# Two-layer conditioned transformer trunk with pooling, attention and gated recurrence

A Trainium2 kernel in Tile, and a series of changes to it. Each change is traced through the code, then its result is given.

Each layer computes normalised features `self.h`, projects them, runs a pooling, a recurrence and an attention branch, joins the three through gated `merge` passes and ends with an output projection and a feed-forward part. The projection weights that `load_w` and `vproj` load are split into `hi` and `lo` F32R tiles, and `mm3` sums three products per tile into PSUM. Generators in `self.fq` hold the first two merges and the early gates, and `fill` issues a piece of them, paced by `PACE`, between the steps of the recurrence (the first merge) and of attention (the second merge and the early gates). TensorE runs in code order under `manual_schedule`, while other engines' ready work may be reordered, and the scheduler adds all waits and hands out slots per tag. PSUM is divided into four banks for `pa` and four that `banks` assigns as two wide accumulators, four narrow ones, or three narrow ones and `pv`.

## The inputs

The reference program's inputs, by name, type and shape:

~~~text
x: float32 [1, 512, 1024]
c: float32 [1, 1024]
ctx: float32 [1, 256, 1024]
c_ctx: float32 [1024]
w_ada: float32 [2, 1024, 6144]
b_ada: float32 [2, 6144]
norm1_w: float32 [2, 1024]
w_in: float32 [2, 1024, 5376]
pool_w: float32 [2, 4, 64, 64]
pool_scale: float32 [2, 256]
q_norm_w: float32 [2, 64]
k_norm_w: float32 [2, 64]
hg_lb_logits: float32 [2, 2, 256]
hg_norm_w: float32 [2, 64]
w_branch_pool: float32 [2, 256, 1024]
w_branch_attn: float32 [2, 512, 1024]
w_branch_hg: float32 [2, 256, 1024]
w_out: float32 [2, 1024, 1024]
norm2_w: float32 [2, 1024]
w_ffn_in: float32 [2, 1024, 5632]
w_ffn_out: float32 [2, 2816, 1024]
~~~

## The kernel

This version passes the check below. Parts that the changes do not touch are left out, as marked.

~~~python
from collections import deque
from contextlib import ExitStack
from itertools import chain
import numpy as np
import concourse.bass as bass
import concourse.tile as tile
from concourse import mybir
from concourse._compat import with_exitstack
F32 = mybir.dt.float32
F32R = mybir.dt.float32r
U8 = mybir.dt.uint8
AF = mybir.ActivationFunctionType
ALU = mybir.AluOpType
AX = mybir.AxisListType
P = 128
D = 1024
KD = D // P
LC = 256
LX = 512
T = LC + LX
DEPTH = 2
EPS = 1e-6
NCH = T // P
DFF = 2816
NJ = DFF // P
JG = ((0, 8), (8, 7), (15, 7))
LEVELS = (1, 2, 4, 8, 16, 32, 64)
WINDOWS = (2, 4, 8, 16)
PADW = 800
PC0, PX0 = 8, 280
NB_ADA = 48
VECW = 48 + 8 + 8 + 2 + 1 + 1 + 1
O_B, O_N1, O_N2, O_PS, O_QN, O_KN, O_HN = 0, 48, 56, 64, 66, 67, 68
O_LB = DEPTH * VECW
PACE = {'hn': 3.5, 'gap': (6.4, 10.2), 'hg': (2.9, 2.6), 'att': (2.6, 1.8), 'head': (2.0, 1.0), 'last': (1.5, 0.6), 'tail': (7.0, 5.0)}
class Trunk:
    def __init__(self, ctx, tc, a):
        self.ctx, self.tc, self.nc, self.a = ctx, tc, tc.nc, a
        self.uid = 0
        self.fq = deque()
        self.side = deque()
        self.credit = 0.0
        self.ahead = 0
        self.pooled = []
        self.pend, self.after = iter(()), lambda: None
    def nm(self, s):
        self.uid += 1
        return f"{s}_{self.uid}"
    def t(self, pool, shape, dt, tag, bufs=None):
        kw = {} if bufs is None else {"bufs": bufs}
        return pool.tile(list(shape), dt, tag=tag, name=self.nm(tag), **kw)
    def pool(self, name, bufs=1, side=None):
        return self.tc.tile_pool(name=name, bufs=bufs, side=side)
    def queue(self, g):
        self.fq.append(g)
        return g
    def fill(self, us):
        self.side_step()
        self.credit += us
        while self.credit > 0 and self.fq:
            try:
                self.credit -= next(self.fq[0])
            except StopIteration:
                self.fq.popleft()
        self.credit = min(self.credit, 0.0)
    def side_step(self, all=False):
        while self.side:
            try:
                next(self.side[0])
                if not all:
                    return
            except StopIteration:
                self.side.popleft()
    def finish(self, g=None):
        while self.fq and (g is None or g in self.fq):
            for _ in self.fq[0]:
                pass
            self.fq.popleft()
        self.credit = 0.0
    @staticmethod
    def now(g):
        try:
            while True:
                next(g)
        except StopIteration as e:
            return e.value
    def setup(self):
        nc, tc, ctx = self.nc, self.tc, self.ctx
        self.cp = ctx.enter_context(self.pool("const"))
        self.hp = ctx.enter_context(self.pool("h"))
        self.wp = ctx.enter_context(self.pool("w", bufs=3))
        self.pa = ctx.enter_context(tc.tile_pool(name="pa", bufs=4, space=bass.MemoryType.PSUM))
        self.pgs = ctx.enter_context(ExitStack())
        self.banks(True)
        self.dp = ctx.enter_context(tc.tile_pool(name="dr", bufs=1, space=bass.MemoryType.DRAM))
        cp = self.cp
        self.cact = self.t(cp, [P, KD, 32], F32, "cact")
        nc.sync.dma_start(out=self.cact, in_=self.a["cT"])
        nc.scalar.activation(self.cact, self.cact, AF.Silu)
        self.vec = self.t(cp, [P, DEPTH * VECW + 8], F32, "vec")
        nc.gpsimd.dma_start(out=self.vec, in_=self.a["vecs"])
        cm = self.t(cp, [P, 3, P], F32, "cm")
        nc.gpsimd.dma_start(out=cm, in_=self.a["cmat"])
        self.ident, self.onesd, self.blk = cm[:, 0, :], cm[:, 1, :], cm[:, 2, :]
        self.rope = self.t(cp, [P, 2, LX], F32, "rope")
        self.masks = self.t(cp, [P, 7, P], U8, "masks")
        self.misc = self.t(cp, [P, 40], F32, "misc")
        nc.gpsimd.dma_start(out=self.misc, in_=self.a["misc"])
        self.edge = self.misc[:, 0:32].rearrange("p (t e c) -> p t e c", t=2, e=2)
        self.invw = self.misc[:, 32:34]
# ... lines 111 to 131 left out
    def v(self, l, off, n):
        return self.vec[:, l * VECW + off:l * VECW + off + n]
# ... lines 134 to 158 left out
    def mod_add(self, l, f0, n, src, nv):
        b = self.v(l, O_B, 48)[:, f0:f0 + n].unsqueeze(2).to_broadcast([P, n, nv])
        self.nc.vector.tensor_tensor(out=self.mod[l][:, f0:f0 + n, 0:nv], in0=src, in1=b, op=ALU.add)
    def mod_derive(self, l, f0, n, nv):
        i, d0 = f0 // 8, f0 % 8
        m = self.mod[l][:, f0:f0 + n, 0:nv]
        if i in (1, 4):
            w = self.v(l, O_N1 if i == 1 else O_N2, 8)[:, d0:d0 + n].unsqueeze(2).to_broadcast([P, n, nv])
            self.nc.vector.scalar_tensor_tensor(out=self.A[l][i // 4][:, d0:d0 + n, 0:nv], in0=m, scalar=1.0, in1=w, op0=ALU.add, op1=ALU.mult)
        if i == 2:
            self.nc.vector.tensor_scalar(out=self.g1h[l][:, d0:d0 + n, 0:nv], in0=m, scalar1=0.5, scalar2=0.0, op0=ALU.mult, op1=ALU.add)
    def ada_rows(self, pool, l):
# ... lines 171 to 175 left out
        for f in range(NB_ADA):
# ... lines 177 to 186 left out
            yield
    def with_ada(self, g):
        i = 0
        while True:
            try:
                yield next(g)
            except StopIteration as e:
                return e.value
            if i % 2 == 0:
                yield next(self.ada, 0.0)
            i += 1
    def load_w(self, src, shape, pool=None, tag=""):
        nc = self.nc
        pool = pool or self.wp
        with self.tc.high_priority(self.ahead):
            raw = self.t(self.wp, shape, F32, "raw", bufs=2)
            nc.sync.dma_start(out=raw, in_=src)
            hi = self.t(pool, shape, F32R, tag + "hi")
            nc.scalar.copy(hi, raw)
            lo = self.t(pool, shape, F32R, tag + "lo")
            nc.vector.tensor_sub(lo, raw, hi.bitcast(F32))
        return hi, lo
    def banks(self, wide, pv=False):
        self.pgs.close()
        n = 2 if wide else 3 if pv else 4
        self.pg = self.pgs.enter_context(self.tc.tile_pool(name=self.nm("pg"), bufs=n, space=bass.MemoryType.PSUM))
        if pv:
            self.pv = self.pgs.enter_context(self.tc.tile_pool(name=self.nm("pv"), bufs=1, space=bass.MemoryType.PSUM))
        self.wide = wide
    def segs(self, full):
        return ((0, LC), (LC, T)) if full else ((LC, T),)
    def acc(self, segs):
        if self.wide:
            c0 = segs[0][0]
            return Acc([(c0, T, self.t(self.pg, [P, 1024], F32, "g")[:, 256 + c0:])])
        return Acc([(s0, s1, self.t(self.pg, [P, 512], F32, "g")[:, 0:s1 - s0]) for s0, s1 in segs])
    def mm3(self, ps, whi, wlo, xhi, xlo, segs, first, last):
        nc = self.nc
        for i, (w, x) in enumerate(((whi, xhi), (wlo, xhi), (whi, xlo))):
            for s0, s1 in segs:
                nc.tensor.matmul(ps.part(s0, s1), w, x[:, s0:s1], start=(first and i == 0), stop=(last and i == 2))
    def product(self, w, xs, nk, segs, take=None):
        ps = None
        for part in (segs,) if self.wide or take is None else [(x,) for x in segs]:
            ps = self.acc(part)
            for kk in range(nk):
                self.mm3(ps, w[0][kk], w[1][kk], xs[0][kk], xs[1][kk], part, kk == 0, kk == nk - 1)
                yield 3 * sum(s1 - s0 for s0, s1 in part) / 2370.0
            for x in ps if take is not None else ():
                take(*x)
        return ps
    def gemm_h(self, w, segs, take=None):
        return self.product([[x[:, kk, :] for kk in range(KD)] for x in w], self.h, KD, segs, take)
    def split(self, hi, lo, src):
        self.nc.scalar.copy(hi, src)
        self.nc.vector.tensor_sub(lo, src, hi.bitcast(F32))
    def rsqrt(self, out, ps, tmp, eng=None):
        nc = self.nc
        eng = eng or nc.vector
        nc.scalar.activation(out, ps, AF.Abs_reciprocal_sqrt, bias=self.eps)
        eng.scalar_tensor_tensor(out=tmp, in0=ps, scalar=EPS, in1=out, op0=ALU.add, op1=ALU.mult)
        eng.scalar_tensor_tensor(out=tmp, in0=tmp, scalar=-0.5, in1=out, op0=ALU.mult, op1=ALU.mult)
        eng.scalar_tensor_tensor(out=out, in0=tmp, scalar=1.5, in1=out, op0=ALU.add, op1=ALU.mult)
    def new_h(self):
        self.h = [[self.t(self.hp, [P, T], F32R, f"h{i}{d}") for d in range(KD)] for i in range(2)]
    def norm(self, x, A, B, g0, g1, pool, nb=4, order=range(KD)):
        nc = self.nc
        n = g1 - g0
        acc = self.t(pool, [P, n], F32, "nacc")
        for d in order:
            if d == order[0]:
                nc.scalar.activation(acc, x[d][:, g0:g1], AF.Square)
            else:
                sq = self.t(pool, [P, n], F32, "nsq", bufs=nb)
                nc.scalar.activation(sq, x[d][:, g0:g1], AF.Square)
                nc.vector.tensor_add(acc, acc, sq)
        yield
        parts = [(s0, s1) for s0, s1 in ((g0, min(g1, LC)), (max(g0, LC), g1)) if s1 > s0]
        r = self.t(pool, [P, n], F32, "nr")
        for s0, s1 in parts:
            ps = self.t(self.pa, [P, 512], F32, "att")
            o = slice(s0 - g0, s1 - g0)
            nc.tensor.matmul(ps[:, :s1 - s0], self.onesd, acc[:, o], start=True, stop=True)
            tmp = self.t(pool, [P, s1 - s0], F32, "nsq", bufs=nb)
            self.rsqrt(r[:, o], ps[:, :s1 - s0], tmp)
        yield
        hi, lo = self.h
        for d in range(KD):
            if d > 0 and d % 2 == 0:
                yield
            for s0, s1 in parts:
                v = 1 if s1 <= LC else 0
                tm = self.t(pool, [P, s1 - s0], F32, "nsq", bufs=nb)
                nc.vector.scalar_tensor_tensor(out=tm, in0=x[d][:, s0:s1], scalar=A[:, d, v:v + 1], in1=r[:, s0 - g0:s1 - g0], op0=ALU.mult, op1=ALU.mult)
                nc.scalar.activation(hi[d][:, s0:s1], tm, AF.Identity, bias=B[:, d, v:v + 1])
                nc.vector.scalar_tensor_tensor(out=lo[d][:, s0:s1], in0=tm, scalar=B[:, d, v:v + 1], in1=hi[d][:, s0:s1].bitcast(F32), op0=ALU.add, op1=ALU.subtract)
    def headnorm(self, dst, src, c0, w, scratch):
        nc = self.nc
        sq = scratch(0)
        nc.scalar.activation(sq[:, c0:], src[:, c0:], AF.Square)
        self.fill(PACE['hn'])
        r = scratch(1)
        for s0, s1 in self.segs(c0 == 0):
            ps = self.t(self.pa, [P, 512], F32, "att")
            n = s1 - s0
            nc.tensor.matmul(ps[:, :n], self.blk, sq[:, s0:s1], start=True, stop=True)
            self.rsqrt(r[:, s0:s1], ps[:, :n], sq[:, s0:s1])
        nc.vector.scalar_tensor_tensor(out=dst[:, c0:], in0=src[:, c0:], scalar=w, in1=r[:, c0:], op0=ALU.mult, op1=ALU.mult)
    def rope_lat(self, q, scratch):
        nc = self.nc
        sh = scratch(0)
        nc.vector.stream_shuffle(sh[:, LC:], q[:, LC:], [i ^ 16 for i in range(32)])
        nc.vector.tensor_mul(sh[:, LC:], sh[:, LC:], self.rope[:, 1])
        nc.vector.tensor_mul(q[:, LC:], q[:, LC:], self.rope[:, 0])
        nc.vector.tensor_add(q[:, LC:], q[:, LC:], sh[:, LC:])
    def vproj(self, l, ws, side):
        nc = self.nc
        with self.pool("vw", side=side) as vp:
            hi = self.t(vp, [P, KD, 384], F32R, "vhi")
            lo = self.t(vp, [P, KD, 384], F32R, "vlo")
            for i in range(3):
                raw = self.t(self.wp, [P, KD, P], F32, "raw", bufs=2)
                with self.tc.high_priority(self.ahead):
                    nc.sync.dma_start(out=raw, in_=ws[i])
                    s = slice(i * P, i * P + P)
                    nc.scalar.copy(hi[:, :, s], raw)
                    nc.vector.tensor_sub(lo[:, :, s], raw, hi[:, :, s].bitcast(F32))
            for tt in (2, 3, 4, 5, 0, 1):
                ps = self.t(self.pa, [P, 512], F32, "att")
                c = slice(tt * P, tt * P + P)
                for kk in range(KD):
                    for i, (x, w) in enumerate(((0, hi), (0, lo), (1, hi))):
                        nc.tensor.matmul(ps[:, :384], self.h[x][kk][:, c], w[:, kk, :], start=(kk == 0 and i == 0), stop=(kk == KD - 1 and i == 2))
                for _ in self.pend:
                    pass
                nc.scalar.copy(self.Vt[:, tt, :], ps[:, 0:256])
                nc.scalar.copy(self.Vv[:, tt, :], ps[:, 256:384])
# ... lines 324 to 337 left out
    def hgrn(self, l, p, kkq, full, hp, bo):
# ... lines 339 to 341 left out
        F = PACE['hg'][l]
# ... lines 343 to 351 left out
        AT = self.t(hp, [P, 2, NCH, P], F32, "AT")
        def plain(X):
            return lambda ph, c: X[ph, c * P:(c + 1) * P]
        def pick(X, s0, n, h, ph=slice(0, P)):
            a = X[ph, 0, s0:s0 + n]
            return bass.AP(a.tensor, a.offset, [a.ap[0], (2 * h, n // (2 * h)), (T + h, 2), (1, h)])
# ... lines 358 to 372 left out
        K = self.t(hp, [P, T], F32, "K")
# ... lines 374 to 381 left out
        for li, h in enumerate(LEVELS):
# ... lines 383 to 385 left out
            def upd(X, e, s0, b):
                x = X[:, s0:].rearrange("p (n e h) -> p n e h", e=2, h=h)[:, :, e, :]
                n0 = s0 // (2 * h)
                nc.vector.tensor_tensor(out=x, in0=x, in1=b[:, n0:].unsqueeze(2).to_broadcast([P, nb - n0, h]), op=ALU.mult)
            def grow():
                upd(k[:, 0], 0, 0, two[:, 0, :, 1])
                upd(k[:, 1], 1, 0, two[:, 1, :, 0])
                upd(qq[:, 1], 1, c0, two[:, 0, :, 0])
                upd(qq[:, 0], 0, c0, two[:, 1, :, 1])
                nc.vector.tensor_mul(nxt, two[:, :, :, 0], two[:, :, :, 1])
            mk = self.masks[:, li, :].unsqueeze(1)
            K = self.t(hp, [P, T], F32, "K")
# ... lines 398 to 461 left out
    def windows(self, t, u, a2, a4, b, full, segs, pool):
# ... lines 463 to 481 left out
        for ph, s in halves:
            for (s0, s1), o in segs:
# ... lines 484 to 487 left out
                yield
    def poolout(self, t, bo):
        nc = self.nc
        t, u, sc, segs = self.pooled.pop(0)
        self.side_step(True)
        yield 1.3
        for (s0, s1), o in segs:
            m = s1 - s0
            pt = self.t(self.pa, [P, 512], F32, "att")
            nc.tensor.matmul(pt[:, :m], self.poolw[:, t, :], u[:, o:o + m], start=True, stop=True)
            nc.scalar.activation(bo[0][t][:, s0:s1], pt[:, :m], AF.Copy, scale=sc)
            nc.vector.scalar_tensor_tensor(out=bo[1][t][:, s0:s1], in0=pt[:, :m], scalar=sc, in1=bo[0][t][:, s0:s1].bitcast(F32), op0=ALU.mult, op1=ALU.subtract)
    def attn_setup(self, ap):
        nc = self.nc
        self.qs2 = [[self.t(ap, [P, T], F32R, f"qs2{i}{o}") for o in range(2)] for i in range(2)]
        self.kl = [[self.t(ap, [P, T], F32R, f"kl{kv}{o}") for o in range(2)] for kv in range(2)]
        for o in range(2):
            pl = slice(64 - 64 * o, 128 - 64 * o)
            for i in range(2):
                nc.gpsimd.memset(self.kl[i][o][pl, :].bitcast(F32), 1.0)
                nc.gpsimd.memset(self.qs2[i][o][pl, :].bitcast(F32), 0.0)
        self.m2 = self.t(ap, [P, 2, 32], F32, "m2")
        nc.gpsimd.memset(self.m2, 0.0)
        self.kv = [None, None]
    def attn_kv(self, kv, k, ap):
        nc = self.nc
        ko = slice(64 * kv, 64 * kv + 64)
        khh = self.t(ap, [P, T], F32R, f"khh{kv}")
        for o in (kv, 1 - kv):
            nc.scalar.copy(khh[64 * o:64 * o + 64, :], k[ko, :])
        for o in (kv, 1 - kv):
            nc.vector.tensor_sub(self.kl[kv][o][64 * o:64 * o + 64, :], k[ko, :], khh[ko, :].bitcast(F32))
        self.kv[kv] = khh
# ... lines 521 to 558 left out
    def attn_rows(self, p, full):
        nc = self.nc
        c0 = 0 if full else LC
        q0 = c0 // P
        n, nr = NCH - q0, 2 * NCH
        pt = self.t(self.pa, [P, P], F32, "att")
        nc.tensor.transpose(pt[:64, :], self.m2.rearrange("p a b -> p (a b)"), self.ident)
        for o in range(2):
            b, r = 64 - 64 * o, 32 * o
            nc.vector.tensor_tensor(out=self.qs2[p % 2][o][b:b + nr, c0:].rearrange("p (a b) -> p a b", b=P), in0=pt[r:r + nr].unsqueeze(1).to_broadcast([nr, n, P]), in1=self.mneg[r:r + nr, q0:].unsqueeze(2).to_broadcast([nr, n, P]), op=ALU.mult)
        return self.head[0]
    def attn_pv(self, p, s, full, ap, oun, sm, hooks):
        nc = self.nc
        kv = p // 2
        khh, kl, s2 = self.kv[kv], self.kl[kv], self.qs2[p % 2]
        vs = slice(64 * kv, 64 * kv + 64)
        jobs = [(LC, T, (sk,)) for sk in range(NCH)]
        if full:
            jobs.append((0, LC, (0, 1)))
        es, pvs = {}, {}
        tot = self.t(ap, [P, 2, LX], F32, "tot")
        def score(i):
            s0, s1, sks = jobs[i]
            n = s1 - s0
            e = es[i] = self.t(ap, [P, 2, 512], F32, "e", bufs=3)
            for o in range(2):
                pst = self.t(self.pa, [P, 512], F32, "att")
                for u, sk in enumerate(sks):
                    kc = slice(sk * P, (sk + 1) * P)
                    nc.tensor.matmul(pst[:, u * n:(u + 1) * n], khh[:, kc], s[o][:, s0:s1], start=True, stop=False)
                    nc.tensor.matmul(pst[:, u * n:(u + 1) * n], kl[o][:, kc], s2[o][:, s0:s1], start=False, stop=True)
                nc.scalar.activation(e[:, o, :], pst, AF.Exp, scale=0.125)
            if s0 > 0 and i > 0:
                nc.vector.tensor_add(tot, es[0] if i == 1 else tot, e)
        def pair(out, w, i, n, start, stop):
            for u, sk in enumerate(jobs[i][2]):
                for o in range(2):
                    nc.tensor.matmul(out[64 * o:64 * o + 64, :n], w(sk), es[i][:, o, u * n:(u + 1) * n], start=(start and u == 0), stop=(stop and u == len(jobs[i][2]) - 1))
        def value(i):
            s0, s1, sks = jobs[i]
            n = s1 - s0
            if s0 not in pvs:
                pvs[s0] = self.t(self.pv, [P, 512], F32, "pv")
            pv = pvs[s0]
            last = sks[-1] == (1 if s0 == 0 else NCH - 1)
            pair(pv, lambda sk: self.Vv[:, sk, vs], i, n, sks[0] == 0, last)
            if last:
                nc.scalar.copy(oun.get()[:, s0:s1], pv[:, :n])
            if s0 == 0:
                ps = self.t(self.pa, [P, 512], F32, "att")
                pair(ps, lambda sk: self.onesd[:, 0:64], i, n, True, True)
                nc.scalar.copy(sm.get()[:, s0:s1], ps[:, :n])
        score(0)
        hooks(0, 0)
        hooks(0, 1)
        score(1)
        for i in range(len(jobs)):
            hooks(i + 1, 0)
            value(i)
            hooks(i + 1, 1)
            if i + 2 < len(jobs):
                score(i + 2)
        return tot
    def attention(self, l, k, qproj, full, ap, bo):
        c0 = 0 if full else LC
        F, FH, FL = PACE['att'][l], PACE['head'][l], PACE['last'][l]
        q = self.now(qproj(0))
        self.attn_kv(0, k, ap)
        self.fill(6.0)
        nxt = self.attn_max(0, q, full, ap)
        next(nxt)
        q = self.now(qproj(1))
        for _ in nxt:
            self.fill(0.6)
        self.fill(3.0)
        s = self.attn_rows(0, full)
        self.fill(3.0)
        late = iter(())
        for p in range(4):
            nxt = self.attn_max(p + 1, q, full, ap) if p < 3 else None
            hi, lo = bo[0][p], bo[1][p]
            oun = Lazy(lambda: self.t(ap, [P, T], F32, "ntmp", bufs=2))
            state = {}
            def hooks(i, half):
                if i > 0 and half == 0:
                    next(late, None)
                if (i, half) == (5, 0):
                    self.now(late)
                    if p < 2:
                        state["q"] = self.now(qproj(p + 2))
                if nxt is not None:
                    if (i, half) == (0, 0) or (1, 1) <= (i, half) < (4, 1):
                        next(nxt, None)
                    elif (i, half) == (4, 1):
                        for _ in nxt:
                            pass
                    elif (i, half) == (5, 1):
                        state["s"] = self.attn_rows(p + 1, full)
                if (i, half) == (3, 1) and p == 0:
                    self.attn_kv(1, k, ap)
                self.fill(0.5 * (F if nxt is not None else FL))
            sm = Lazy(lambda: self.t(ap, [P, T], F32, "sm"))
            tot = self.attn_pv(p, s, full, ap, oun, sm, hooks)
            late = self.attn_out(c0, oun.get(), tot, sm.get(), hi, lo)
            if p == 3:
                self.now(late)
            self.fill(FH)
            s, q = state.get("s"), state.get("q")
    def attn_out(self, c0, oun, tot, sm, hi, lo):
        nc = self.nc
        ps = self.t(self.pa, [P, 512], F32, "att")
        for o in range(2):
            nc.tensor.matmul(ps[64 * o:64 * o + 64, :], self.onesd[:, 0:64], tot[:, o, :], start=True, stop=True)
        nc.scalar.copy(sm[:, LC:], ps)
        yield
        for s0 in range(c0, T, 128):
            nc.vector.reciprocal(sm[:, s0:s0 + 128], sm[:, s0:s0 + 128])
            if c0 > 0 or s0 % 256 > 0:
                yield
        nc.vector.scalar_tensor_tensor(out=oun[:, c0:], in0=oun[:, c0:], scalar=1.0 / D, in1=sm[:, c0:], op0=ALU.mult, op1=ALU.mult)
        self.split(hi[:, c0:], lo[:, c0:], oun[:, c0:])
    def gate(self, w, full, pool):
        c0 = 0 if full else LC
        t = Lazy(lambda: self.t(pool, [P, T], F32, "tanh", bufs=2))
        def take(s0, s1, a):
            self.nc.scalar.activation(t.get()[:, s0:s1], a, AF.Tanh, scale=0.5)
        yield from self.gemm_h(w, self.segs(full), take)
        return t.get()
    def branch(self, w, col, nk, bo, full, take):
        return self.product([[x[:, kk, col:col + P] for kk in range(nk)] for x in w], bo, nk, self.segs(full), take)
    def early_gates(self, ws, full, pool, ready):
        c0 = 0 if full else LC
        for d in range(KD):
            if ready.stop:
                return
            g = self.gate(self.load_w(ws[d], [P, KD, P]), full, pool)
            th = yield from g
            self.nc.sync.dma_start(out=ready.dr[d][:, c0:], in_=th[:, c0:])
            ready.n = d + 1
    def merge(self, ws, wsrc, nk, bo, full, pool, done, prev=None, ready=None):
        nc = self.nc
        c0 = 0 if full else LC
        per = 8 // nk
        wb = th = None
        for d in range(KD + 1):
            nth = None
            if d < KD and ready is not None and d < ready.n:
                nth = self.t(pool, [P, T], F32, "tanh", bufs=2)
                nc.sync.dma_start(out=nth[:, c0:], in_=ready.dr[d][:, c0:])
            elif d < KD:
                g = self.gate(self.load_w(ws[d], [P, KD, P]), full, pool)
                nth = yield from (g if d == 0 else self.with_ada(g))
            if d > 0:
                e = d - 1
                if e % per == 0:
                    wb = self.load_w(wsrc[e // per], [P, nk, P * per])
                y = self.t(pool, [P, T], F32, "ybuf", bufs=1 if ready is None else 2)
                if prev is not None:
                    nc.sync.dma_start(out=y[:, c0:], in_=prev[e][:, c0:])
                t = y if prev is None else th
                def take(s0, s1, a):
                    nc.vector.scalar_tensor_tensor(out=t[:, s0:s1], in0=th[:, s0:s1], scalar=1.0, in1=a, op0=ALU.add, op1=ALU.mult)
                yield from self.with_ada(self.branch(wb, (e % per) * P, nk, bo, full, take))
                if prev is not None:
                    nc.vector.tensor_add(y[:, c0:], y[:, c0:], th[:, c0:])
                done(e, y)
            th = nth
    def layer(self, l, full, pre):
        nc, tc = self.nc, self.tc
        near, far = ("left", "right") if full else ("right", "left")
        c0 = 0 if full else LC
        segs = self.segs(full)
        W = self.a["w_in"][l]
        with tc.manual_schedule(engines={mybir.EngineType.SP}) if full else ExitStack():
            gates = pre([W[p] for p in range(2)])
        mp = tc.tile_pool(name=f"mp{l}", bufs=1, side=near)
# ... lines 735 to 738 left out
        hgp = tc.tile_pool(name=f"hg{l}", bufs=1, side=near)
        hg = hgp.__enter__()
        self.poolw = self.t(hg, [P, 2, P], F32, "poolw")
        nc.gpsimd.dma_start(out=self.poolw, in_=self.a["pool_w"][l])
        self.hg_gate = [self.t(hg, [P, T], F32, f"hgate{p}") for p in range(2)]
        for t, ps in zip(self.hg_gate, gates):
            for s0, s1, a in ps:
# ... lines 746 to 758 left out
        hwp = QP(hws.enter_context(tc.tile_pool(name=f"hw{l}", bufs=1, side=near)))
# ... lines 760 to 764 left out
        mgp = tc.tile_pool(name=f"mg{l}", bufs=1, side=far)
# ... lines 766 to 774 left out
        def spill(i):
            return lambda d, y: nc.sync.dma_start(out=ydr[i][d][:, c0:], in_=y[:, c0:])
        self.ada = iter(())
        def swap():
            pps.close()
            if full:
                ap = pps.enter_context(self.pool("ada1", side=far))
                self.ada = chain.from_iterable(self.ada_group(ap, 0, (f,), 7, KD // 2) for f in range(16, 48, 4))
            yield 0.0
        self.queue(swap())
        self.queue(self.merge([W[13 + d] for d in range(KD)], self.a["w_bp"][l], 2, bo_p, full, mge, spill(0)))
# ... lines 786 to 788 left out
        self.finish()
        assert next(self.ada, None) is None
        pps.close()
        hws.close()
        hgp.__exit__(None, None, None)
        bap = tc.tile_pool(name=f"ba{l}", bufs=1, side=near)
        bae = bap.__enter__()
        bo_a = [[self.t(bae, [P, T], F32R, f"boa{i}{t}") for t in range(4)] for i in range(2)]
        atp = tc.tile_pool(name=f"at{l}", bufs=1, side=near)
        at = atp.__enter__()
        self.attn_setup(at)
        self.queue(self.merge([W[26 + d] for d in range(KD)], self.a["w_bh"][l], 2, bo_h, full, mge, spill(1), ydr[0]))
        ready = Ready([self.t(self.dp, [P, T], F32, f"tdr{d}") for d in range(KD)])
        self.queue(self.early_gates([W[34 + d] for d in range(KD)], full, mge, ready))
        k = self.t(at, [P, T], F32, "sm")
        self.now(self.gemm_h(self.load_w(W[21], [P, KD, P]), self.segs(True), lambda s0, s1, a: nc.scalar.copy(k[:, s0:s1], a)))
        self.banks(False, True)
        def early(i):
            return self.t(at, [P, 2, 512], F32, "e", bufs=3).rearrange("p a b -> p (a b)")[:, 0:T]
        def later(i):
            return self.t(at, [P, T], F32, "ntmp", bufs=2)
        self.headnorm(k, k, 0, self.v(l, O_KN, 1), early)
        self.rope_lat(k, later)
        def qproj(i):
            scratch = early if i == 0 else later
            q = self.t(at, [P, T], F32, "q") if i != 1 else early(0)
            yield from self.gemm_h(self.load_w(W[22 + i], [P, KD, P]), segs, lambda s0, s1, a: nc.scalar.copy(q[:, s0:s1], a))
            self.headnorm(q, q, c0, self.v(l, O_QN, 1), scratch)
            self.rope_lat(q, scratch)
            return q
        self.attention(l, k, qproj, full, at, bo_a)
        self.fill(PACE['tail'][l])
        ready.stop = True
        self.finish()
        atp.__exit__(None, None, None)
        mgp.__exit__(None, None, None)
        yp = tc.tile_pool(name=f"y{l}", bufs=1, side=far)
        ype = yp.__enter__()
        yh = [[self.t(ype, [P, T], F32R, f"y{i}{d}") for d in range(KD)] for i in range(2)]
        adp = ExitStack()
        ymp = adp.enter_context(self.pool(f"ym{l}", side=far))
        for c in self.merge([W[34 + d] for d in range(KD)], self.a["w_ba"][l], 4, bo_a, full, ymp,
                            lambda d, y: self.split(yh[0][d][:, c0:], yh[1][d][:, c0:], y[:, c0:]), ydr[1], ready):
            pass
        adp.close()
        self.banks(full)
        bap.__exit__(None, None, None)
        mp.__exit__(None, None, None)
        xpool = tc.tile_pool(name=f"xr{l}", bufs=1, side=near)
        xe = xpool.__enter__()
        x = [self.t(xe, [P, T], F32, f"x{d}") for d in range(KD)]
        for d in range(KD):
            nc.sync.dma_start(out=x[d][:, c0:], in_=self.xsrc[d][:, c0:])
        groups = ((LC, T), (0, LC)) if full else ((LC, 512), (512, T))
        npool = tc.tile_pool(name=f"n{l}", bufs=1, side=near)
        ne = npool.__enter__()
        norms = self.grouped(groups, lambda d, p, t: self.load_w(self.a["w_out"][l, d], [P, KD, P], p, t), KD, lambda i: (yh[0][i], yh[1][i]),
                             x, self.g1h[l], self.A[l][1], self.mod[l][:, 24:32, :], ne, near)
        yp.__exit__(None, None, None)
        with self.pool(f"u{l}", side=far) as up:
            adap = ExitStack()
            ada = iter(())
            for g, (j0, nj) in enumerate(JG):
# ... lines 852 to 885 left out
                else:
                    for d in range(KD):
# ... lines 888 to 891 left out
                        for s0, s1 in segs:
                            self.resid(x[d], self.mod[l][:, 40:48, :], d, ps.part(s0, s1), s0, s1)
                        if not full and g == len(JG) - 1:
                            nc.sync.dma_start(out=self.a["out"][:, d], in_=x[d][:, LC:])
        return x, xpool, norms, npool
    def gemm_part(self, ws, outs, tg, half=False):
        nc = self.nc
        wo = list(zip(ws, outs))
        order = [(kk, x) for kk in range(KD) for x in wo]
        if half:
            order = order[:len(order) // 2]
            for i in range(0, len(wo), 2):
                order += [(kk, x) for kk in range(KD // 2, KD) for x in wo[i:i + 2]]
        for kk, ((hi, lo), o) in order:
            if True:
                for i, (w, x) in enumerate(((hi, 0), (lo, 0), (hi, 1))):
                    nc.tensor.matmul(o, w[:, kk, :], self.h[x][kk][:, tg[0]:tg[1]], start=(kk == 0 and i == 0), stop=(kk == KD - 1 and i == 2))
    def first_tiles(self, ws, groups, norms, segs):
        accs = []
        for i in range(len(ws)):
            if i < 2 or not self.wide:
                accs.append(self.acc(segs))
            else:
                accs.append(Acc([(s0, s1, self.t(self.pa, [P, 512], F32, "att")[:, 0:s1 - s0]) for s0, s1 in segs]))
        def outs(i, tg):
            return accs[i].part(*tg)
        n = len(ws)
        self.gemm_part(ws[:2], [outs(i, groups[0]) for i in range(2)], groups[0])
        next(norms)
        self.gemm_part(ws[2:], [outs(i, groups[0]) for i in range(2, n)], groups[0])
        for _ in norms:
            pass
        self.gemm_part(ws, [outs(i, groups[1]) for i in range(n)], groups[1], True)
        return accs
    def grouped(self, groups, wload, nk, src, x, g, A, B, pool, side):
        norms = []
        ws = {}
        keep = 4 if nk == KD else 3
        kept = [d for d in range(KD) if not 2 <= d < 2 + keep][-3:] + list(range(2, 2 + keep))
        with self.pool(self.nm("wc"), side=side) as wc:
            for gi, (g0, g1) in enumerate(groups):
                order = range(KD) if gi == 0 else range(KD - 1, -1, -1)
# ... lines 934 to 956 left out
    def resid(self, x, g, d, ps, s0, s1):
        v = 1 if s0 == 0 else 0
        self.nc.vector.scalar_tensor_tensor(out=x[:, s0:s1], in0=ps, scalar=g[:, d, v:v + 1], in1=x[:, s0:s1], op0=ALU.mult, op1=ALU.add)
    def run(self):
        nc, tc = self.nc, self.tc
        with tc.manual_schedule(engines={mybir.EngineType.PE}):
            self.body()
    def body(self):
# ... lines 965 to 967 left out
        def start(wsrc):
            def half(n):
                for _ in range(n):
                    for g in gs:
                        next(g)
            with ExitStack() as st:
# ... lines 974 to 978 left out
                for d in range(KD):
                    nc.sync.dma_start(out=x[d], in_=self.xsrc[d])
                next(n)
                next(n)
                self.new_h()
                for i in range(4):
                    ag = self.ada_group(ap, 0, (2 * i, KD + 2 * i), 12, KD)
                    next(ag)
                    if i > 0:
                        half(2)
                    self.now(ag)
                    if i == 0:
                        gs = [self.gemm_h(self.load_w(w, [P, KD, P]), self.segs(True)) for w in wsrc]
                    next(n, None)
                half(1)
                return [self.now(g) for g in gs]
        x, xpool, n, npool = self.layer(0, True, start)
        xdr = [self.t(self.dp, [P, T], F32, f"xdr{d}") for d in range(KD)]
        for d in range(KD):
            nc.sync.dma_start(out=xdr[d][:, LC:], in_=x[d][:, LC:])
        self.xsrc = xdr
        def second(wsrc):
            self.banks(False)
            ps = [self.acc(self.segs(False)) for _ in wsrc]
            self.gemm_part([self.load_w(w, [P, KD, P]) for w in wsrc], [p.part(LC, T) for p in ps], (LC, T))
            self.pend = n
            self.after = lambda: (npool.__exit__(None, None, None), xpool.__exit__(None, None, None))
            return ps
        _, xpool1, _, npool1 = self.layer(1, False, second)
        npool1.__exit__(None, None, None)
        xpool1.__exit__(None, None, None)
class Acc:
    def __init__(self, parts):
        self.parts = parts
    def __iter__(self):
        return iter(self.parts)
    def part(self, s0, s1):
        for p0, p1, ap in self.parts:
            if p0 <= s0 and s1 <= p1:
                return ap[:, s0 - p0:s1 - p0]
class Ready:
    def __init__(self, dr):
        self.dr, self.n, self.stop = dr, 0, False
class Lazy:
    def __init__(self, make):
        self.make, self.tile = make, None
    def get(self):
        if self.tile is None:
            self.tile = self.make()
        return self.tile
class QP:
    BUFS = {"K": 2}
    def __init__(self, pool):
        self.pool = pool
    def tile(self, shape, dt, tag=None, name=None, bufs=None):
        return self.pool.tile(shape, dt, tag=tag, name=name, bufs=bufs or self.BUFS.get(tag, 1))
@with_exitstack
def kernel_body(ctx: ExitStack, tc: tile.TileContext, aps: dict):
    Trunk(ctx, tc, aps).run()
GRID_W = 64
IN_SIZES = (256, 512, 128, 128, 256, 256, 256, 256, 256, 1024, 1024, 1024)
def _in_order():
    off = np.concatenate([[0], np.cumsum(IN_SIZES)]) // P
    pool, q, k, v, hq, hi, zf, zb, hgate, gp, ga, gh = (int(o) for o in off[:-1])
    o = [hgate, hgate + 1, hi, hi + 1, v, zf, zb, hq, pool, pool + 1, zf + 1, zb + 1, hq + 1]
    o += [gp + d for d in range(8)] + [k] + [q + i for i in range(4)]
    o += [gh + d for d in range(8)] + [ga + d for d in range(8)]
    return o
def _tiles(w, kk, width):
    L, K, N = w.shape
    return np.ascontiguousarray(w.reshape(L, kk, P, N // width, width).transpose(0, 3, 2, 1, 4))
def _feat(v):
    L, N = v.shape
    return v.reshape(L, N // P, P).transpose(2, 0, 1)
# ... lines 1053 to 1085 left out
def _pack(x, c, ctx, c_ctx, w_ada, b_ada, norm1_w, w_in, pool_w, pool_scale, q_norm_w, k_norm_w, hg_lb_logits,
          hg_norm_w, w_branch_pool, w_branch_attn, w_branch_hg, w_out, norm2_w, w_ffn_in, w_ffn_out):
    f = np.float32
    A = {}
# ... lines 1090 to 1120 left out
def kernel(**inputs):
# ... lines 1122 to 1126 left out
    for name, a in packed.items():
        arrays[f"in_{name}_dram"] = a
        aps[name] = nc.dram_tensor(f"in_{name}_dram", a.shape, mybir.dt.from_np(a.dtype), kind="ExternalInput").ap()
    aps["out"] = nc.dram_tensor("out_0_dram", (P, KD, LX), F32, kind="ExternalOutput").ap()
# ... lines 1131 to 1136 left out
~~~

## The check

Each version is built for the chip and then run in the instruction-level simulator with its race detector on. The run must end, and the outputs must be finite and agree with the reference within bounds. A version can fail by a data race (a PSUM bank conflict among them), a semaphore race, a deadlock, NaN or inf, wrong values, a read of memory that it has not written, or a refusal by the build. The simulator fills memory that was never written with NaN and refuses most reads of bytes that still belong to an earlier tile. Tile gives a tile its slot at its first write; tiles of one tag take their slots in the order in which the code first writes them, while other ready work may be reordered; a deadlock over slots is found when the kernel is built.

## Change 1, to the kernel above

This one passes the check and is taken as given; a later change starts from it.

~~~diff
--- before.py
+++ after.py
@@ -32,7 +32,7 @@
 VECW = 48 + 8 + 8 + 2 + 1 + 1 + 1
 O_B, O_N1, O_N2, O_PS, O_QN, O_KN, O_HN = 0, 48, 56, 64, 66, 67, 68
 O_LB = DEPTH * VECW
-PACE = {'hn': 3.5, 'gap': (6.4, 10.2), 'hg': (2.9, 2.6), 'att': (2.6, 1.8), 'head': (2.0, 1.0), 'last': (1.5, 0.6), 'tail': (7.0, 5.0)}
+PACE = {'hn': 3.5, 'gap': (6.4, 10.2), 'hg': (2.9, 2.6), 'att': (2.4, 2.2), 'head': (1.5, 1.0), 'last': (1.0, 0.8), 'tail': (7.0, 5.0)}
 class Trunk:
     def __init__(self, ctx, tc, a):
         self.ctx, self.tc, self.nc, self.a = ctx, tc, tc.nc, a
@@ -206,11 +206,10 @@
             lo = self.t(pool, shape, F32R, tag + "lo")
             nc.vector.tensor_sub(lo, raw, hi.bitcast(F32))
         return hi, lo
-    def banks(self, wide, pv=False):
+    def banks(self, wide):
         self.pgs.close()
-        n = 2 if wide else 3 if pv else 4
-        self.pg = self.pgs.enter_context(self.tc.tile_pool(name=self.nm("pg"), bufs=n, space=bass.MemoryType.PSUM))
-        if pv:
+        self.pg = self.pgs.enter_context(self.tc.tile_pool(name=self.nm("pg"), bufs=2 if wide else 3, space=bass.MemoryType.PSUM))
+        if not wide:
             self.pv = self.pgs.enter_context(self.tc.tile_pool(name=self.nm("pv"), bufs=1, space=bass.MemoryType.PSUM))
         self.wide = wide
     def segs(self, full):
@@ -279,7 +278,11 @@
                 tm = self.t(pool, [P, s1 - s0], F32, "nsq", bufs=nb)
                 nc.vector.scalar_tensor_tensor(out=tm, in0=x[d][:, s0:s1], scalar=A[:, d, v:v + 1], in1=r[:, s0 - g0:s1 - g0], op0=ALU.mult, op1=ALU.mult)
                 nc.scalar.activation(hi[d][:, s0:s1], tm, AF.Identity, bias=B[:, d, v:v + 1])
-                nc.vector.scalar_tensor_tensor(out=lo[d][:, s0:s1], in0=tm, scalar=B[:, d, v:v + 1], in1=hi[d][:, s0:s1].bitcast(F32), op0=ALU.add, op1=ALU.subtract)
+                if d % 2 == 0:
+                    nc.vector.scalar_tensor_tensor(out=lo[d][:, s0:s1], in0=tm, scalar=B[:, d, v:v + 1], in1=hi[d][:, s0:s1].bitcast(F32), op0=ALU.add, op1=ALU.subtract)
+                else:
+                    nc.scalar.activation(tm, tm, AF.Identity, bias=B[:, d, v:v + 1])
+                    nc.gpsimd.tensor_sub(lo[d][:, s0:s1], tm, hi[d][:, s0:s1].bitcast(F32))
     def headnorm(self, dst, src, c0, w, scratch):
         nc = self.nc
         sq = scratch(0)
@@ -296,7 +299,7 @@
         nc = self.nc
         sh = scratch(0)
         nc.vector.stream_shuffle(sh[:, LC:], q[:, LC:], [i ^ 16 for i in range(32)])
-        nc.vector.tensor_mul(sh[:, LC:], sh[:, LC:], self.rope[:, 1])
+        nc.gpsimd.tensor_mul(sh[:, LC:], sh[:, LC:], self.rope[:, 1])
         nc.vector.tensor_mul(q[:, LC:], q[:, LC:], self.rope[:, 0])
         nc.vector.tensor_add(q[:, LC:], q[:, LC:], sh[:, LC:])
     def vproj(self, l, ws, side):
@@ -644,16 +647,16 @@
                     next(late, None)
                 if (i, half) == (5, 0):
                     self.now(late)
-                    if p < 2:
-                        state["q"] = self.now(qproj(p + 2))
                 if nxt is not None:
-                    if (i, half) == (0, 0) or (1, 1) <= (i, half) < (4, 1):
+                    if (i, half) < (4, 1) and i + half != 1 or (i, half) == (1, 0):
                         next(nxt, None)
                     elif (i, half) == (4, 1):
                         for _ in nxt:
                             pass
-                    elif (i, half) == (5, 1):
+                    elif (i, half) == (5, 0):
                         state["s"] = self.attn_rows(p + 1, full)
+                if (i, half) == (5, 1) and p < 2:
+                    state["q"] = self.now(qproj(p + 2))
                 if (i, half) == (3, 1) and p == 0:
                     self.attn_kv(1, k, ap)
                 self.fill(0.5 * (F if nxt is not None else FL))
@@ -720,7 +723,7 @@
                     nc.vector.scalar_tensor_tensor(out=t[:, s0:s1], in0=th[:, s0:s1], scalar=1.0, in1=a, op0=ALU.add, op1=ALU.mult)
                 yield from self.with_ada(self.branch(wb, (e % per) * P, nk, bo, full, take))
                 if prev is not None:
-                    nc.vector.tensor_add(y[:, c0:], y[:, c0:], th[:, c0:])
+                    nc.gpsimd.tensor_add(y[:, c0:], y[:, c0:], th[:, c0:])
                 done(e, y)
             th = nth
     def layer(self, l, full, pre):
@@ -796,13 +799,13 @@
         bo_a = [[self.t(bae, [P, T], F32R, f"boa{i}{t}") for t in range(4)] for i in range(2)]
         atp = tc.tile_pool(name=f"at{l}", bufs=1, side=near)
         at = atp.__enter__()
+        self.banks(False)
         self.attn_setup(at)
         self.queue(self.merge([W[26 + d] for d in range(KD)], self.a["w_bh"][l], 2, bo_h, full, mge, spill(1), ydr[0]))
         ready = Ready([self.t(self.dp, [P, T], F32, f"tdr{d}") for d in range(KD)])
         self.queue(self.early_gates([W[34 + d] for d in range(KD)], full, mge, ready))
         k = self.t(at, [P, T], F32, "sm")
         self.now(self.gemm_h(self.load_w(W[21], [P, KD, P]), self.segs(True), lambda s0, s1, a: nc.scalar.copy(k[:, s0:s1], a)))
-        self.banks(False, True)
         def early(i):
             return self.t(at, [P, 2, 512], F32, "e", bufs=3).rearrange("p a b -> p (a b)")[:, 0:T]
         def later(i):
@@ -811,7 +814,7 @@
         self.rope_lat(k, later)
         def qproj(i):
             scratch = early if i == 0 else later
-            q = self.t(at, [P, T], F32, "q") if i != 1 else early(0)
+            q = self.t(at, [P, T], F32, "q")
             yield from self.gemm_h(self.load_w(W[22 + i], [P, KD, P]), segs, lambda s0, s1, a: nc.scalar.copy(q[:, s0:s1], a))
             self.headnorm(q, q, c0, self.v(l, O_QN, 1), scratch)
             self.rope_lat(q, scratch)
@@ -820,6 +823,8 @@
         self.fill(PACE['tail'][l])
         ready.stop = True
         self.finish()
+        if full:
+            self.banks(True)
         atp.__exit__(None, None, None)
         mgp.__exit__(None, None, None)
         yp = tc.tile_pool(name=f"y{l}", bufs=1, side=far)
@@ -831,7 +836,6 @@
                             lambda d, y: self.split(yh[0][d][:, c0:], yh[1][d][:, c0:], y[:, c0:]), ydr[1], ready):
             pass
         adp.close()
-        self.banks(full)
         bap.__exit__(None, None, None)
         mp.__exit__(None, None, None)
         xpool = tc.tile_pool(name=f"xr{l}", bufs=1, side=near)
@@ -909,7 +913,7 @@
     def first_tiles(self, ws, groups, norms, segs):
         accs = []
         for i in range(len(ws)):
-            if i < 2 or not self.wide:
+            if i < (2 if self.wide else 3):
                 accs.append(self.acc(segs))
             else:
                 accs.append(Acc([(s0, s1, self.t(self.pa, [P, 512], F32, "att")[:, 0:s1 - s0]) for s0, s1 in segs]))
~~~

## Change 2, to the kernel above

~~~diff
--- before.py
+++ after.py
@@ -32,7 +32,7 @@
 VECW = 48 + 8 + 8 + 2 + 1 + 1 + 1
 O_B, O_N1, O_N2, O_PS, O_QN, O_KN, O_HN = 0, 48, 56, 64, 66, 67, 68
 O_LB = DEPTH * VECW
-PACE = {'hn': 3.5, 'gap': (6.4, 10.2), 'hg': (2.9, 2.6), 'att': (2.6, 1.8), 'head': (2.0, 1.0), 'last': (1.5, 0.6), 'tail': (7.0, 5.0)}
+PACE = {'hn': 3.5, 'gap': (6.4, 10.2), 'hg': (2.9, 2.6), 'att': (1.7, 1.5), 'head': (2.0, 0.6), 'last': (1.5, 1.2), 'tail': (7.0, 5.0)}
 class Trunk:
     def __init__(self, ctx, tc, a):
         self.ctx, self.tc, self.nc, self.a = ctx, tc, tc.nc, a
@@ -91,7 +91,8 @@
         self.wp = ctx.enter_context(self.pool("w", bufs=3))
         self.pa = ctx.enter_context(tc.tile_pool(name="pa", bufs=4, space=bass.MemoryType.PSUM))
         self.pgs = ctx.enter_context(ExitStack())
-        self.banks(True)
+        self.pg = self.pgs.enter_context(tc.tile_pool(name="pg", bufs=2, space=bass.MemoryType.PSUM))
+        self.wide = True
         self.dp = ctx.enter_context(tc.tile_pool(name="dr", bufs=1, space=bass.MemoryType.DRAM))
         cp = self.cp
         self.cact = self.t(cp, [P, KD, 32], F32, "cact")
~~~

The change lowers or raises several attention entries of `PACE` and opens the first `pg` pool directly in `setup` instead of through `banks(True)`. Two things are to be checked: whether `self.pgs` and `self.wide` are left in the state that `acc` and later `banks` calls rely on, and whether a `merge` that `fill` pauses at the new points leaves enough `wp` and `pg` slots for `qproj`.

`self.pgs` is a fresh `ExitStack`, so the `close()` inside `banks(True)` has nothing to close there. The new lines enter a pool of `bufs=2` into the same stack and set `self.wide = True`. `acc` then asks for `[P, 1024]` F32 tiles of two banks each: four banks beside the four of `pa`, which makes the eight banks of the Trainium skill's page "PSUM — Partial Sum Buffer". A later `banks` call closes this pool, since it sits in `self.pgs`, and names its own through `nm`, so "pg" has no namesake. `self.pv` is first used in `value`, after `banks(False, True)`.

`fill` stops a `merge` only at a yield. Inside a gate the merge still needs the gate's weight and `wb`; inside a branch, `wb` alone. That is at most two of three `hi` and `lo` slots, and `qproj` loads one. Narrow `product` opens one segment and calls `take` before the next `acc`, so the paused merge keeps one `g` slot of three and `qproj` alternates over two. The new `PACE` values only choose among these yields.

Verdict: it passes the check.

Result: the version passed the check.

## Change 3, to the kernel above

~~~diff
--- before.py
+++ after.py
@@ -831,7 +831,6 @@
                             lambda d, y: self.split(yh[0][d][:, c0:], yh[1][d][:, c0:], y[:, c0:]), ydr[1], ready):
             pass
         adp.close()
-        self.banks(full)
         bap.__exit__(None, None, None)
         mp.__exit__(None, None, None)
         xpool = tc.tile_pool(name=f"xr{l}", bufs=1, side=near)
@@ -998,7 +997,9 @@
             nc.sync.dma_start(out=xdr[d][:, LC:], in_=x[d][:, LC:])
         self.xsrc = xdr
         def second(wsrc):
-            self.banks(False)
+            self.pgs.close()
+            self.pg = self.pgs.enter_context(tc.tile_pool(name="pg1", bufs=4, space=bass.MemoryType.PSUM))
+            self.wide = False
             ps = [self.acc(self.segs(False)) for _ in wsrc]
             self.gemm_part([self.load_w(w, [P, KD, P]) for w in wsrc], [p.part(LC, T) for p in ps], (LC, T))
             self.pend = n
~~~

The change removes the `banks(full)` call after the last merge of a layer and has `second` open a four-buffer `pg1` pool itself. Two things are to be checked: whether all accumulators that `first_tiles` holds open at once find slots in the `pg` pool left over from attention, and whether `second` closes the old pools with no live tile and fits `pg1` beside `pa` in PSUM.

`banks(False, True)` leaves `pg` with three one-bank slots and `self.wide` False. In layer 0 `segs` has two parts, so `self.acc(segs)` makes two tiles per weight, and `if i < 2 or not self.wide:` takes all of them from `pg`. `first_tiles` works on two pairs, `ws[:2]` and `ws[2:]`: four accumulators, eight tiles. Suppose at best that readers have emptied every (LC, T) tile. The last `gemm_part` call has `groups[1]`, (0, LC), and `half` True, so TensorE issues kk 0 to 3 for all four weights before kk 4 to 7 of any. Three (0, LC) tiles take three slots. The fourth's first matmul waits for a slot, and the `stop` matmuls of the first three stand behind it in TensorE's fixed order. No reader can release them, so the circle is closed. If the readers of the second pair's (LC, T) tiles wait for the first pair's (0, LC) sums, two slots stay taken and the stop comes earlier, at the second weight's first (0, LC) matmul.

In `second`, `self.pgs.close()` returns four banks, and `pg1` fits beside `pa`. Layer 1 repeats the fault: `banks(False, True)` replaces `pg1`, and four one-tile accumulators face three slots. Layer 0 stands first in TensorE's order and is met first.

Verdict: it deadlocks.

Result: the version deadlocked.

~~~text
DeadlockException: Deadlock detected!
Tile adar_1084_6547 (needed by I-6548, InstDMACopy from kernel.py::178) is waiting for a slot of tag 'adar' of pool 'adar0' (bufs=2); all of that tag's slots are held by adar_1078_6535, adar_1081_6541.
Tile hi_1088_6555 (needed by I-6556, InstTensorCopy from kernel.py::205) is waiting for a slot of tag 'hi' of pool 'w' (bufs=3); all of that tag's slots are held by hi_1040_6247, hi_1043_6253, hi_1046_6259.
Tile raw_1109_6692 (needed by I-6693, InstDMACopy from kernel.py::203) is waiting for a slot of tag 'raw' of pool 'w' (bufs=2); all of that tag's slots are held by raw_1087_6553, raw_1090_6559.
Tile g_1053_6271 (needed by I-6416, InstMatmult from kernel.py::907) is waiting for a slot of tag 'g' of pool 'pg_519' (bufs=3); all of that tag's slots are held by g_1051_6269, g_1056_6274, g_1058_6276.
[cut]
~~~

## Change 4, on top of change 1

~~~diff
--- before.py
+++ after.py
@@ -913,7 +913,7 @@
     def first_tiles(self, ws, groups, norms, segs):
         accs = []
         for i in range(len(ws)):
-            if i < (2 if self.wide else 3):
+            if i < 2 or not self.wide:
                 accs.append(self.acc(segs))
             else:
                 accs.append(Acc([(s0, s1, self.t(self.pa, [P, 512], F32, "att")[:, 0:s1 - s0]) for s0, s1 in segs]))
@@ -1002,7 +1002,9 @@
             nc.sync.dma_start(out=xdr[d][:, LC:], in_=x[d][:, LC:])
         self.xsrc = xdr
         def second(wsrc):
-            self.banks(False)
+            self.pgs.close()
+            self.pg = self.pgs.enter_context(tc.tile_pool(name="pg1", bufs=4, space=bass.MemoryType.PSUM))
+            self.wide = False
             ps = [self.acc(self.segs(False)) for _ in wsrc]
             self.gemm_part([self.load_w(w, [P, KD, P]) for w in wsrc], [p.part(LC, T) for p in ps], (LC, T))
             self.pend = n
~~~

The change lets `first_tiles` take every narrow accumulator from `pg` and has `second` open a four-buffer `pg1` pool in place of `banks(False)`. Two things are to be checked: whether `pv` exists, within the eight PSUM banks, by the time `value` asks for it, and whether the `pg` pool in force when layer 1 reaches `first_tiles` has a slot for each accumulator held open.

`second` closes the old stack and opens `pg1` with four one-bank buffers beside the four of `pa`, without `pv`. Layer 1 then calls `self.banks(False)` before `self.attn_setup(at)`: this closes `pg1` and opens `pg` with `bufs=2 if wide else 3`, three, and `pv` with one. Three, one and four make eight banks, and `value` runs later, so `pv` exists.

After attention only `if full:` changes the banks. Layer 1 has `full` False, so three `pg` slots remain and `self.wide` is False. `if i < 2 or not self.wide:` now sends every accumulator to `pg`, where the version it starts from took three and put the next in `pa`. The pairs `ws[:2]` and `ws[2:]` need four tiles of one segment. On TensorE, in code order, the first pair takes two slots for `groups[0]` and the third weight the last. The fourth weight's kk 0 matmul waits. The three held tiles still await their `groups[1]` matmuls, issued by the last `gemm_part` call behind that matmul, so none is released and the build stops in deadlock.

Verdict: it deadlocks.

Result: the version deadlocked.

~~~text
DeadlockException: Deadlock detected!
Tile hi_2354_14799 (needed by I-14800, InstTensorCopy from kernel.py::205) is waiting for a slot of tag 'hi' of pool 'w' (bufs=3); all of that tag's slots are held by hi_2321_14520, hi_2324_14526, hi_2327_14532.
Tile g_2335_14545 (needed by I-14605, InstMatmult from kernel.py::912) is waiting for a slot of tag 'g' of pool 'pg_1843' (bufs=3); all of that tag's slots are held by g_2332_14542, g_2333_14543, g_2334_14544.
Tile raw_2364_14866 (needed by I-14867, InstDMACopy from kernel.py::203) is waiting for a slot of tag 'raw' of pool 'w' (bufs=2); all of that tag's slots are held by raw_2353_14797, raw_2356_14803.
If the tiles on a line above must be live at the same time, raise bufs= for their tag or give some of them another tag.
  line 1137, in kernel: with tile.TileContext(nc) as tc:
~~~

## Change 5, to the kernel above

~~~diff
--- before.py
+++ after.py
@@ -609,13 +609,11 @@
                 pair(ps, lambda sk: self.onesd[:, 0:64], i, n, True, True)
                 nc.scalar.copy(sm.get()[:, s0:s1], ps[:, :n])
         score(0)
-        hooks(0, 0)
-        hooks(0, 1)
+        hooks(0)
         score(1)
         for i in range(len(jobs)):
-            hooks(i + 1, 0)
+            hooks(i + 1)
             value(i)
-            hooks(i + 1, 1)
             if i + 2 < len(jobs):
                 score(i + 2)
         return tot
@@ -639,24 +637,25 @@
             hi, lo = bo[0][p], bo[1][p]
             oun = Lazy(lambda: self.t(ap, [P, T], F32, "ntmp", bufs=2))
             state = {}
-            def hooks(i, half):
-                if i > 0 and half == 0:
+            def hooks(i):
+                if i > 0:
                     next(late, None)
-                if (i, half) == (5, 0):
+                if i == 5:
                     self.now(late)
-                    if p < 2:
-                        state["q"] = self.now(qproj(p + 2))
                 if nxt is not None:
-                    if (i, half) == (0, 0) or (1, 1) <= (i, half) < (4, 1):
+                    if i < 4:
                         next(nxt, None)
-                    elif (i, half) == (4, 1):
+                        next(nxt, None)
+                    elif i == 4:
                         for _ in nxt:
                             pass
-                    elif (i, half) == (5, 1):
+                    elif i == 5:
                         state["s"] = self.attn_rows(p + 1, full)
-                if (i, half) == (3, 1) and p == 0:
+                if i == 5 and p < 2:
+                    state["q"] = self.now(qproj(p + 2))
+                if i == 3 and p == 0:
                     self.attn_kv(1, k, ap)
-                self.fill(0.5 * (F if nxt is not None else FL))
+                self.fill(F if nxt is not None else FL)
             sm = Lazy(lambda: self.t(ap, [P, T], F32, "sm"))
             tot = self.attn_pv(p, s, full, ap, oun, sm, hooks)
             late = self.attn_out(c0, oun.get(), tot, sm.get(), hi, lo)
~~~

The change merges the two half-step hooks of `attn_pv` into one call per job and regroups the `attn_max`, `attn_rows`, `qproj` and `attn_kv` steps within it. Two things are to be checked: whether `attn_max(p + 1)` has completed `self.m2` and its reads of `q` before `attn_rows` and `qproj(p + 2)` run, and whether `score` always finds an `"e"` slot while `qproj(1)`'s result occupies one.

`hooks` calls `next(nxt, None)` twice for each i below 4 and exhausts `nxt` at i 4. Only at i 5 come `attn_rows(p + 1, full)` and then `qproj(p + 2)`. With seven or six jobs, `hooks(i + 1)` reaches 5 in both layers. Every write of `self.m2` and every read of `q` by `attn_max(p + 1)` therefore stands earlier in the code. `qproj(2)` reuses the `"q"` slot of `qproj(0)`, whose `attn_max(0)` was drained before the loop; `qproj(3)` reuses that of `qproj(2)`, drained at hook 4 of p 1. `self.now(late)` has ended the previous use of `"ntmp"`, and the current `oun` is first written in `value(5)`, after `hooks(6)`.

Tag `"e"` has three slots. At p 0 the result of `qproj(1)` keeps one, and `score(0)` and `score(1)` take two. `score(i + 2)` follows `value(i)`, the last reader of `es[i]`; the `tot` add that reads it was issued in an earlier `score`. Two score tiles plus `q` make three, and no hook writes an `"e"` tile while those are held.

Verdict: it passes the check.

Result: the version passed the check.
